# A change to a kernel

A Trainium2 kernel in Tile. Each change is traced through the code before it is run; then its result is given, and at the end why.

## The inputs

From the reference program:

~~~python
D_MODEL = 2048
BATCH = 1
SEQ = 256
DEPTH = 1
CHUNK = 64
N_META = 16
D_MIX = D_MODEL
ATTN_WIDTH = D_MIX // 2
N_DIFF_HEADS = 8
DIFF_HEAD_DIM = ATTN_WIDTH // (2 * N_DIFF_HEADS)
V_HEAD_DIM = 2 * DIFF_HEAD_DIM
ROT_DIM = DIFF_HEAD_DIM // 4
ROPE_THETA = 500000.0
Q_BLOCK = 128
SSD_WIDTH = D_MIX - ATTN_WIDTH
SSD_HEAD_DIM = 64
N_SSD_HEADS = SSD_WIDTH // SSD_HEAD_DIM
N_SSD_GROUPS = 2
HEADS_PER_GROUP = N_SSD_HEADS // N_SSD_GROUPS
D_STATE = 128
CONV_WIDTH = 4
CONV_DIM = SSD_WIDTH + 2 * N_SSD_GROUPS * D_STATE
D_FF = 5632
EPS = 1e-6
IN_PROJ_DIM = 3 * ATTN_WIDTH + SSD_WIDTH + CONV_DIM + N_SSD_HEADS
kernel_name = "hymba_diffattn_ssd_macaron_block"
_first_inputs = setup_inputs
~~~

The reference program's inputs, by name, type and shape:

~~~text
x: float32 [1, 256, 2048]
meta_tokens: float32 [16, 2048]
ffn1_norm: float32 [1, 2048]
ffn1_w_gate: float32 [1, 2048, 5632]
ffn1_w_up: float32 [1, 2048, 5632]
ffn1_w_down: float32 [1, 5632, 2048]
mix_norm: float32 [1, 2048]
w_in: float32 [1, 2048, 5648]
q_norm: float32 [1, 64]
k_norm: float32 [1, 64]
lambda_q1: float32 [1, 64]
lambda_k1: float32 [1, 64]
lambda_q2: float32 [1, 64]
lambda_k2: float32 [1, 64]
attn_out_norm: float32 [1, 128]
conv_w: float32 [1, 4, 1536]
conv_b: float32 [1, 1536]
dt_bias: float32 [1, 16]
a_log: float32 [1, 16]
d_skip: float32 [1, 16]
ssd_norm: float32 [1, 1024]
w_out: float32 [1, 2048, 2048]
ffn2_norm: float32 [1, 2048]
ffn2_w_gate: float32 [1, 2048, 5632]
ffn2_w_up: float32 [1, 2048, 5632]
ffn2_w_down: float32 [1, 5632, 2048]
~~~

## The kernel

This version passes the check below.

~~~python
import math
from collections import deque
from contextlib import ExitStack
import concourse.bass as bass
import concourse.tile as tile
from concourse import mybir
from concourse._compat import with_exitstack
F32 = mybir.dt.float32
F32R = mybir.dt.float32r
BF16 = mybir.dt.bfloat16
I32 = mybir.dt.int32
AF = mybir.ActivationFunctionType
ALU = mybir.AluOpType
AX = mybir.AxisListType
P = 128
D = 2048
KC = D // P
SEQ = 256
META = 16
T = SEQ + META
CHUNK = 64
DFF = 5632
NF = DFF // P
SWEEPS = ((0, 24), (24, NF))
EPS = 1e-6
ROOT_MAX = 1.8446743e19
NH = 8
HD = 64
NSH = 16
LAM_INIT = 0.8 - 0.6 * math.exp(-0.3 * 0)
ROPE_THETA = 500000.0
ROT = 16
RAW_BUFS = 5
HL_BUFS = 4
STEP = 1.5
WARM = 12
C_ID, C_Z, C_TRI, C_COS, C_SIN, C_SCAN, C_N = 0, 128, 160, 288, 560, 832, 1104
R_MIX, R_F2, R_SSD, R_CW, R_CB, R_AN, R_QN, R_KN, R_DS, R_DT, R_AL, R_LAM, R_N = (
    0, 16, 32, 40, 88, 100, 101, 102, 103, 111, 127, 143, 399)
OQ, OK, OV, OZ, OX = 0, 1024, 2048, 3072, 4096
def _plan():
    plan = []
    def add(name, k0, k1, col, kk=2, cols=512):
        plan.extend((name, k * P, kk, col, cols) for k in range(k0, k1, kk))
    def ffn(i):
        for fa, fb in SWEEPS:
            for f in range(fa, fb, 4):
                add(f"ffn{i}_w_gate", 0, KC, f * P)
                add(f"ffn{i}_w_up", 0, KC, f * P)
            for dg in range(4):
                add(f"ffn{i}_w_down", fa, fb, dg * 512)
    ffn(1)
    for g in range(3):
        add("w_in", 0, KC, OX + g * 512)
    for o in (OZ, OK, OQ, OV):
        add("w_in", 0, KC, o)
        add("w_in", 0, KC, o + 512)
    for k0 in (8, 0):
        for dg in range(4):
            add("w_out", k0, k0 + 8, dg * 512)
    ffn(2)
    return plan
TT = ((0, P), (P, P), (2 * P, T - 2 * P))
@with_exitstack
def hymba_block(ctx: ExitStack, tc: tile.TileContext, h0, pars, consts, dtw, wts, out):
    nc = tc.nc
    cp = ctx.enter_context(tc.tile_pool(name="cp", bufs=1))
    wp = ctx.enter_context(tc.tile_pool(name="wp", bufs=3))
    up = ctx.enter_context(tc.tile_pool(name="up", bufs=14))
    sp = ctx.enter_context(tc.tile_pool(name="sp", bufs=2))
    acc_pool = ctx.enter_context(tc.tile_pool(name="acc", bufs=5, space=bass.MemoryType.PSUM))
    ps_pool = ctx.enter_context(tc.tile_pool(name="ps", bufs=3, space=bass.MemoryType.PSUM))
    dp = ctx.enter_context(tc.tile_pool(name="dp", bufs=1, space=bass.MemoryType.DRAM))
    uid = [0]
    def nm(s):
        uid[0] += 1
        return f"{s}_{uid[0]}"
    n_acc = [0]
    def acc_tile():
        n_acc[0] += 1
        return acc_pool.tile([P, 512], F32, tag=f"acc{n_acc[0] % 5}", name=nm("acc"), bufs=1)
    def ps_tile():
        return ps_pool.tile([P, 512], F32, tag="ps", name=nm("ps"))
    def slot(shape, dt=F32):
        return up.tile(shape, dt, tag="u", name=nm("u"))
    class Lazy(dict):
        def __init__(self, shape, dt=F32):
            self.args = shape, dt
        def __missing__(self, i):
            self[i] = slot(*self.args)
            return self[i]
    def tmp(tag, shape, bufs=2, dt=F32):
        return sp.tile(shape, dt, tag=tag, name=nm(tag), bufs=bufs)
    def row_tmp(n=T, m=P):
        return tmp("t", [P, T + 4], 8)[0:m, 0:n]
    def bc(ap, shape):
        return ap.to_broadcast(shape)
    plan = [(kk, cols) for _, _, kk, _, cols in _plan()]
    W = {"raw": 0, "split": 0, "use": 0, "ahead": 1, "raws": {}, "tiles": {}}
    def load_raw(upto):
        while W["raw"] < min(upto, len(plan)):
            i = W["raw"]
            kk, cols = plan[i]
            raw = wp.tile([P, kk, cols], F32, tag="raw", name=nm("raw"), bufs=RAW_BUFS)
            nc.sync.dma_start(raw, wts[i].rearrange("p (k c) -> p k c", k=kk))
            W["raws"][W["raw"]] = raw
            W["raw"] += 1
    def split(upto):
        while W["split"] < min(upto, len(plan)):
            i = W["split"]
            load_raw(i + 1)
            raw = W["raws"].pop(i)
            kk, cols = plan[i]
            hi = wp.tile([P, kk, cols], F32R, tag="hi", name=nm("hi"), bufs=HL_BUFS)
            nc.scalar.copy(hi, raw)
            lo = wp.tile([P, kk, cols], F32R, tag="lo", name=nm("lo"), bufs=HL_BUFS)
            nc.vector.tensor_tensor(lo, raw, hi.bitcast(F32), ALU.subtract)
            W["tiles"][i] = hi, lo
            W["split"] += 1
    def wtile():
        i = W["use"]
        W["use"] += 1
        load_raw(i + RAW_BUFS)
        split(i + 1 + W["ahead"])
        return W["tiles"].pop(i)
    bg = deque()
    nop = lambda: None
    done = set()
    credit = [0.0]
    def later(cost, fn, *args, label=None):
        bg.append((cost, lambda: fn(*args), label))
    def later_first(cost, fn, *args):
        bg.appendleft((cost, lambda: fn(*args), None))
    def run_one():
        cost, fn, label = bg.popleft()
        fn()
        if label:
            done.add(label)
        return cost
    def step():
        credit[0] = min(credit[0] + STEP, 2 * STEP)
        while bg and credit[0] > 0:
            credit[0] -= run_one()
    def need(label):
        while label not in done:
            run_one()
    def mm3(ps, st_hi, st_lo, mv_hi, mv_lo, first, last):
        close_run(nc.tensor.matmul(ps, st_hi, mv_hi, start=first, stop=False))
        nc.tensor.matmul(ps, st_hi, mv_lo, start=False, stop=False)
        nc.tensor.matmul(ps, st_lo, mv_hi, start=False, stop=last)
    def mm2(ps, st_hi, st_lo, mv, first, last):
        close_run(nc.tensor.matmul(ps, st_hi, mv, start=first, stop=False))
        nc.tensor.matmul(ps[:, SEQ:2 * SEQ], st_lo, mv[:, 0, :], start=False, stop=last)
    run_open = [False]
    def pe(ins):
        tc.keep_in_program_order(ins)
        run_open[0] = True
    def close_run(ins):
        if run_open[0]:
            tc.keep_in_program_order(ins)
            run_open[0] = False
    def project(t0):
        accs = [acc_tile() for _ in range(4)]
        for kt in range(KC // 2):
            hi, lo = wtile()
            for c in range(4):
                for k in range(2):
                    kc = 2 * kt + k
                    w = hi[:, k, c * P:(c + 1) * P], lo[:, k, c * P:(c + 1) * P]
                    if t0:
                        mm2(accs[c], *w, y[:, kc, :, t0:T], kc == 0, kc == KC - 1)
                    else:
                        mm3(accs[c][:, 0:T], *w, yh[:, kc, :], yl[:, kc, :], kc == 0, kc == KC - 1)
            step()
        return accs if t0 else [a[:, 0:T] for a in accs]
    def join(dst, ps):
        nc.scalar.copy(dst, ps[:, SEQ:2 * SEQ])
        nc.vector.tensor_tensor(dst, ps[:, 0:SEQ], dst, ALU.add)
    ones = cp.tile([P, P], F32, name="ones")
    nc.vector.memset(ones, 1.0)
    hx = cp.tile([P, KC + KC * T], F32, name="hx")
    pf1 = hx[:, 0:KC]
    hflat = hx[:, KC:]
    hT = hflat.rearrange("p (k t) -> p k t", k=KC)
    for i in range(KC // 2):
        a, b_ = (KC + 2 * T * i) * (i > 0), KC + 2 * T * (i + 1)
        nc.sync.dma_start(hx[:, a:b_], h0[:, a:b_])
        load_raw(min(i + 1, RAW_BUFS))
    cst = cp.tile([P, C_TRI], F32, name="cst")
    nc.gpsimd.dma_start(cst, consts[:, 0:C_TRI])
    ident = cst[:, C_ID:C_ID + P]
    zsel = cst[:, C_Z:C_Z + 32]
    pcol = cp.tile([P, R_N], F32, name="pcol")
    nc.gpsimd.dma_start(pcol, pars)
    dsk = pcol[:, R_DS:R_DS + 8]
    lam_in = pcol[:, R_LAM:R_N].rearrange("p (i d) -> p i d", i=4)
    warm = ps_tile()
    for _ in range(WARM):
        nc.tensor.matmul(warm[:, 0:P], ones, ones, start=True, stop=True)
    wcol = cp.tile([P, 1], F32, name="wcol")
    nc.scalar.copy(wcol, ones[:, 0:1])
    def pc(i):
        return pcol[:, i:i + 1]
    y = cp.tile([P, KC, 2, T], F32R, name="y")
    yh, yl = y[:, :, 0, :], y[:, :, 1, :]
    ssq = cp.tile([P, T], F32, name="ssq")
    rm = cp.tile([P, T], F32, name="rm")
    def new_y(kc, wcol, t0, sums):
        h = hT[:, kc, t0:T]
        nc.scalar.activation(yh[:, kc, t0:T], h, AF.Copy, scale=pc(wcol + kc))
        nc.vector.scalar_tensor_tensor(yl[:, kc, t0:T], h, pc(wcol + kc), yh[:, kc, t0:T].bitcast(F32),
                                       ALU.mult, ALU.subtract)
        if sums and kc == 0:
            nc.scalar.activation(ssq[:, t0:T], h, AF.Square)
        elif sums:
            q = row_tmp(T - t0)
            nc.scalar.activation(q, h, AF.Square)
            nc.vector.tensor_tensor(ssq[:, t0:T], ssq[:, t0:T], q, ALU.add)
    def rsqrt(v, s, r):
        nc.vector.tensor_scalar(s.bitcast(I32), v.bitcast(I32), 1, None, ALU.logical_shift_right)
        nc.vector.tensor_scalar(r.bitcast(I32), s.bitcast(I32), -1.0, 1597463007.0, ALU.mult, ALU.add)
        nc.vector.tensor_scalar(v, v, -0.5, None, ALU.mult)
        for _ in range(3):
            nc.vector.tensor_tensor(s, r, v, ALU.mult)
            nc.vector.tensor_tensor(s, s, r, ALU.mult)
            nc.vector.scalar_tensor_tensor(r, s, 1.5, r, ALU.add, ALU.mult)
    def rstd_of(v, width, r):
        nc.vector.tensor_scalar(v, v, 1.0 / width, EPS, ALU.mult, ALU.add)
        rsqrt(v, tmp("rc", [P, 5])[:, 0:v.shape[1]], r)
    def spread(r, spans, dst, label=None, first=False):
        ds = []
        for i, (t0, n) in enumerate(spans):
            d = row_tmp(n, n)
            nc.vector.tensor_scalar(d, ident[0:n, 0:n], r[0:n, i:i + 1], None, ALU.mult)
            ds.append(d)
        def finish():
            ps = ps_tile()
            for d, (t0, n) in zip(ds, spans):
                nc.tensor.matmul(ps[:, t0:t0 + n], ones[0:n, :], d, start=True, stop=True)
            nc.scalar.copy(dst, ps[:, 0:dst.shape[1]])
        bg.appendleft((0.7, finish, label))
        bg.appendleft((1.5, nop, None))
    def col_sums(s, spans, v):
        ps = ps_tile()
        for i, (t0, n) in enumerate(spans):
            nc.tensor.matmul(ps[0:n, 2 * i:2 * i + 2], s[:, t0:t0 + n], ones[:, 0:2], start=True, stop=True)
        for i, (t0, n) in enumerate(spans):
            nc.vector.tensor_copy(v[0:n, i:i + 1], ps[0:n, 2 * i:2 * i + 1])
    def y_piece(i):
        for kc in (2 * i, 2 * i + 1):
            h, w = hT[:, kc, :], pf1[:, kc:kc + 1]
            nc.scalar.activation(yh[:, kc, :], h, AF.Copy, scale=w)
            nc.vector.scalar_tensor_tensor(yl[:, kc, :], h, w, yh[:, kc, :].bitcast(F32), ALU.mult, ALU.subtract)
    def square(kc):
        if kc == 0:
            tc.keep_in_program_order(nc.scalar.activation(ssq, hT[:, kc, :], AF.Square))
        else:
            q = row_tmp()
            tc.keep_in_program_order(nc.scalar.activation(q, hT[:, kc, :], AF.Square))
            nc.vector.tensor_tensor(ssq, ssq, q, ALU.add)
    rmv, rmc = (cp.tile([P, 5], F32, name=n) for n in ("rmv", "rmc"))
    def norm_a(spans):
        nc.vector.memset(rmv, 1.0)
        col_sums(ssq, spans, rmv)
    def norm_b():
        rstd_of(rmv, float(D), rmc)
    ZT = ((0, P), (P, P))
    y_piece(0)
    y_piece(1)
    for i in range(2, KC // 2):
        later(1.5, y_piece, i)
    for kc in range(0, KC, 4):
        later(1.5, lambda kc=kc: [square(k) for k in range(kc, kc + 4)])
    later(1.5, nop)
    later(1.5, norm_a, TT)
    later(1.5, norm_b)
    later(1.5, lambda: spread(rmc, TT, rm, "rm1"))
    def ffn(t0, evac):
        n = T - t0
        for si, (fa, fb) in enumerate(SWEEPS):
            gs = []
            for f in range(fa, fb, 4):
                pg = project(t0)
                sg = slot([P, 4, n])
                early = W["ahead"] == 1
                W["ahead"] = HL_BUFS - 1
                if t0:
                    for c in range(4):
                        join(sg[:, c, :], pg[c])
                        pg[c] = sg[:, c, :]
                for c in range(4):
                    if early:
                        nc.scalar.copy(sg[:, c, :], pg[c])
                    else:
                        nc.vector.tensor_tensor(sg[:, c, :], pg[c], rm[:, t0:T], ALU.mult)
                        nc.scalar.activation(sg[:, c, :], sg[:, c, :], AF.Silu)
                pu = project(t0)
                if early:
                    need("rm1")
                    for c in range(4):
                        nc.vector.tensor_tensor(sg[:, c, :], sg[:, c, :], rm, ALU.mult)
                        nc.scalar.activation(sg[:, c, :], sg[:, c, :], AF.Silu)
                gh, gl = slot([P, 4, n], F32R), slot([P, 4, n], F32R)
                if t0:
                    us = [row_tmp(SEQ) for _ in range(4)]
                    for c in range(4):
                        join(us[c], pu[c])
                    pu = us
                for c in range(4):
                    nc.vector.tensor_tensor(sg[:, c, :], pu[c], sg[:, c, :], ALU.mult)
                    nc.scalar.copy(gh[:, c, :], sg[:, c, :])
                    nc.vector.tensor_tensor(gl[:, c, :], sg[:, c, :], gh[:, c, :].bitcast(F32), ALU.subtract)
                gs.append((gh, gl))
            evac(si, fa, fb, gs)
    def evac1(si, fa, fb, gs):
        for dg in range(4):
            accs = [acc_tile() for _ in range(4)]
            for f in range(fa, fb, 2):
                hi, lo = wtile()
                gh, gl = gs[(f - fa) // 4]
                for c in range(4):
                    for k in range(2):
                        j = (f - fa) % 4 + k
                        mm3(accs[c][:, 0:T], hi[:, k, c * P:(c + 1) * P], lo[:, k, c * P:(c + 1) * P],
                            gh[:, j, :], gl[:, j, :], f + k == fa, f + k == fb - 1)
            ts = []
            for c in range(4):
                t = row_tmp()
                nc.vector.scalar_tensor_tensor(t, accs[c][:, 0:T], 0.5, rm, ALU.mult, ALU.mult)
                ts.append(t)
            for c in range(4):
                kc = dg * 4 + c
                nc.vector.tensor_tensor(hT[:, kc, :], hT[:, kc, :], ts[c], ALU.add)
                if si == 1:
                    new_y(kc, R_MIX, 0, True)
    ffn(0, evac1)
    mc = slot([P, C_N - C_TRI])
    nc.gpsimd.dma_start(mc, consts[:, C_TRI:C_N])
    tri = mc[:, 0:P]
    cos_t = mc[:, C_COS - C_TRI:C_COS - C_TRI + T]
    sin_t = mc[:, C_SIN - C_TRI:C_SIN - C_TRI + T]
    scan_m = mc[0:NSH, C_SCAN - C_TRI:C_SCAN - C_TRI + T]
    def small(name, n=1):
        return cp.tile([P, n], F32, name=name)
    ls, nlam, il, leps, lthr, an8 = small("ls", 2), small("nlam"), small("il"), small("leps"), small("lthr"), small("an8")
    ea = small("ea", NSH)
    lamv = small("lamv", 2)
    shuf = [i ^ 8 for i in range(32)]
    def small_params():
        lp = lam_in[:, 0::2, :]
        tc.keep_in_program_order(nc.vector.tensor_tensor(lp, lp, lam_in[:, 1::2, :], ALU.mult))
        nc.vector.reduce_sum(ls, lp, axis=AX.X)
        nc.scalar.activation(ls, ls, AF.Exp)
        tc.keep_in_program_order(nc.scalar.activation(ea, pcol[:, R_AL:R_AL + NSH], AF.Exp))
        nc.vector.tensor_tensor(nlam, ls[:, 0:1], ls[:, 1:2], ALU.subtract)
        nc.vector.tensor_scalar(nlam, nlam, LAM_INIT, -1.0, ALU.add, ALU.mult)
        nc.vector.scalar_tensor_tensor(il, nlam, -1.0, nlam, ALU.mult, ALU.max)
        nc.vector.tensor_scalar(il, il, 1.0, None, ALU.max)
        nc.vector.reciprocal(il, il)
        nc.vector.tensor_tensor(nlam, nlam, il, ALU.mult)
        nc.vector.tensor_copy(lamv[:, 0:1], il)
        nc.vector.tensor_copy(lamv[:, 1:2], nlam)
        nc.vector.tensor_scalar(leps, il, il, EPS, ALU.mult, ALU.mult)
        nc.vector.tensor_scalar(leps, leps, 1e-37, None, ALU.max)
        nc.vector.tensor_scalar(lthr, il, ROOT_MAX, None, ALU.mult)
        nc.vector.tensor_tensor(lthr, lthr, lthr, ALU.mult)
        tc.keep_in_program_order(nc.vector.tensor_scalar(an8, pc(R_AN), 1.0 - LAM_INIT, None, ALU.mult))
    later(1.5, nop)
    later(1.0, norm_a, TT + ((META, P), (META + P, P)))
    later(1.0, norm_b)
    later(0.7, lambda: spread(rmc, TT, rm, "rm"))
    later(1.0, small_params)
    st = {"A": {}}
    dcol = cp.tile([P, 3, NSH], F32, name="dcol")
    dacol = cp.tile([P, 3, NSH], F32, name="dacol")
    a64 = cp.tile([NSH, T], F32, name="a64")
    brow = cp.tile([P, T], F32, name="brow")
    bcol = cp.tile([P, 3, P], F32, name="bcol")
    nc.gpsimd.memset(bcol[:, 2, :], 0.0)
    ends = [META - 1 + CHUNK * i for i in range(5)]
    def dt_1():
        ps = ps_tile()
        for i, (t0, n) in enumerate(TT):
            nc.tensor.transpose(ps[0:n, i * P:(i + 1) * P], dt_r[:, t0:t0 + n], ident)
        nc.vector.memset(dcol, 0.0)
        for i, (t0, n) in enumerate(TT):
            part = ps[0:n, i * P:(i + 1) * P].rearrange("p (q h) -> p h q", q=4)[:, 0:NSH, :]
            nc.vector.reduce_sum(dcol[0:n, i, :], part, axis=AX.X)
            nc.vector.tensor_tensor(dcol[0:n, i, :], dcol[0:n, i, :], pcol[0:n, R_DT:R_DT + NSH], ALU.add)
    def dt_2():
        sh = [P, 3, NSH]
        e, m, q = tmp("de", sh, 1), tmp("dm", sh, 1), tmp("dq", sh, 1)
        v = dcol
        nc.vector.scalar_tensor_tensor(e, v, -1.0, v, ALU.mult, ALU.max)
        nc.scalar.activation(e, e, AF.Exp, scale=-1.0)
        nc.vector.tensor_scalar(m, e, 2.0, None, ALU.add)
        nc.vector.reciprocal(m, m)
        nc.vector.tensor_tensor(e, e, m, ALU.mult)
        nc.vector.tensor_tensor(m, e, e, ALU.mult)
        nc.vector.tensor_scalar(v, v, 0.0, None, ALU.max)
        nc.vector.tensor_scalar(q, m, 1.0 / 15.0, None, ALU.mult)
        for k in (13.0, 11.0, 9.0, 7.0, 5.0, 3.0):
            nc.vector.scalar_tensor_tensor(q, q, 1.0 / k, m, ALU.add, ALU.mult)
        nc.vector.scalar_tensor_tensor(q, q, 1.0, e, ALU.add, ALU.mult)
        nc.vector.scalar_tensor_tensor(v, q, 2.0, v, ALU.mult, ALU.add)
        nc.vector.scalar_tensor_tensor(dacol, v, -1.0, bc(ea.unsqueeze(1), sh), ALU.mult, ALU.mult)
    def dt_3():
        ps = ps_tile()
        for i, (t0, n) in enumerate(TT):
            nc.tensor.transpose(ps[0:NSH, t0:t0 + n], dacol[0:n, i, :], ident[0:n, 0:n])
        nc.vector.tensor_tensor_scan(a64, scan_m, ps[0:NSH, 0:T], 0.0, ALU.mult, ALU.add)
        a_d = dp.tile([NSH, SEQ], F32, name="a_d")
        nc.gpsimd.dma_start(a_d, a64[:, META:T])
        st["a_d"] = a_d
    def dt_4():
        r, na = row_tmp(T, NSH), row_tmp(T, NSH)
        nc.vector.tensor_scalar(r[:, 0:META], a64[:, 0:META], -1.0, a64[:, 15:16], ALU.mult, ALU.add)
        for c in range(1, 4):
            lo_ = META + (c - 1) * CHUNK
            nc.vector.tensor_scalar(r[:, lo_:lo_ + CHUNK], a64[:, lo_:lo_ + CHUNK], -1.0,
                                    a64[:, ends[c]:ends[c] + 1], ALU.mult, ALU.add)
        nc.vector.tensor_scalar(na, a64, -1.0, None, ALU.mult)
        nc.gpsimd.memset(brow, -1e30)
        for c in range(1, 5):
            row = brow[32 * (c - 1):32 * (c - 1) + NSH, :]
            s0 = META + (c - 1) * CHUNK
            nc.vector.tensor_copy(row[:, s0:s0 + CHUNK], na[:, s0:s0 + CHUNK])
            if c > 1:
                s00 = s0 - CHUNK
                e = a64[:, ends[c - 1]:ends[c - 1] + 1]
                prev = brow[32 * (c - 2):32 * (c - 2) + NSH, :]
                nc.vector.tensor_scalar(row[:, 0:s00], prev[:, 0:s00], e, None, ALU.add)
                nc.vector.tensor_copy(row[:, s00:s0], r[:, s00:s0])
            else:
                nc.vector.tensor_copy(row[:, 0:s0], r[:, 0:s0])
    def dt_5():
        ps = ps_tile()
        for i, (t0, n) in enumerate(TT):
            nc.tensor.transpose(ps[0:n, i * P:(i + 1) * P], brow[:, t0:t0 + n], ident)
        nc.scalar.copy(bcol[:, 0:2, :].rearrange("p a b -> p (a b)"), ps[:, 0:2 * P])
        nc.scalar.copy(bcol[0:16, 2, :], ps[0:16, 2 * P:3 * P])
    def load_A(q):
        t = slot([P, 4, SEQ])
        nc.gpsimd.dma_start(t, st["a_d"][4 * q:4 * q + 4, :].partition_broadcast(P))
        st["A"][q] = t
    wdt = row_tmp(KC * NSH + 16)
    dt_r = row_tmp()
    def dt_w():
        nc.gpsimd.dma_start(wdt, dtw)
        w = wdt[:, 0:KC * NSH].rearrange("p (k h) -> p k h", h=NSH)
        nc.vector.tensor_tensor(w, w, bc(pcol[:, R_MIX:R_MIX + KC].unsqueeze(2), [P, KC, NSH]), ALU.mult)
    def dt_mm():
        ps = ps_tile()
        for kc in range(KC):
            i = kc % 4
            nc.tensor.matmul(ps[32 * i:32 * i + 32, 0:T], wdt[:, kc * NSH:kc * NSH + 32], hT[:, kc, :],
                             start=kc < 4, stop=kc >= KC - 4)
        nc.vector.tensor_tensor(dt_r, ps[:, 0:T], rm, ALU.mult)
    dt_w()
    later(1.0, dt_mm)
    later(0.7, dt_1)
    later(2.0, dt_2)
    later(0.7, nop)
    later(0.7, dt_3)
    later(2.0, dt_4)
    later(0.7, dt_5)
    xs = Lazy([P, 4, T])
    def conv_a(ps):
        xp = tmp("t", [P, T + 4], 8)
        nc.gpsimd.memset(xp[:, 0:3], 0.0)
        nc.vector.tensor_tensor(xp[:, 3:3 + T], ps, rm, ALU.mult)
        return xp
    def conv_b_(xp, ch):
        c = row_tmp()
        nc.scalar.activation(c, xp[:, 0:T], AF.Copy, scale=pc(R_CW + ch))
        for k in range(1, 4):
            nc.vector.scalar_tensor_tensor(c, xp[:, k:k + T], pc(R_CW + 12 * k + ch), c, ALU.mult, ALU.add)
        nc.scalar.activation(xs[ch // 4][:, ch % 4, :], c, AF.Silu, bias=pc(R_CB + ch))
    for g in range(3):
        pj = project(0)
        need("rm")
        xps = [conv_a(p) for p in pj]
        for c in range(4):
            later(1.35, conv_b_, xps[c], 4 * g + c, label=f"conv{4 * g + c}")
    Xd = Lazy([P, 1024])
    later(0.1, lambda: nc.gpsimd.memset(Xd[2], 0.0))
    def x_step(c):
        ps = ps_tile()
        src = xs[c // 4][:, c % 4, :]
        for i, (t0, n) in enumerate(TT):
            nc.tensor.transpose(ps[0:n, i * P:(i + 1) * P], src[:, t0:t0 + n], ident)
        for i, (t0, n) in enumerate(TT):
            nc.vector.tensor_tensor(Xd[i][0:n, c * P:(c + 1) * P].rearrange("p (h e) -> p h e", h=2),
                                    ps[0:n, i * P:(i + 1) * P].rearrange("p (h e) -> p h e", h=2),
                                    bc(dcol[0:n, i, 2 * c:2 * c + 2].unsqueeze(2), [n, 2, 64]), ALU.mult)
    S = [cp.tile([P, 416], F32, name=f"S_{g}") for g in range(2)]
    def cb_step(g):
        B, C = xs[2][:, g, :], xs[2][:, 2 + g, :]
        ps = ps_tile()
        nc.tensor.matmul(ps[:, 0:256], B[:, 0:P], C[:, META:T], start=True, stop=True)
        nc.tensor.matmul(ps[:, 256:400], B[:, P:2 * P], C[:, P:T], start=True, stop=True)
        nc.tensor.matmul(ps[0:16, 400:416], B[:, 2 * P:T], C[:, 2 * P:T], start=True, stop=True)
        nc.gpsimd.memset(S[g][:, 400:416], 0.0)
        nc.scalar.copy(S[g][:, 0:400], ps[:, 0:400])
        nc.vector.tensor_tensor(S[g][:, 0:P - META], ps[:, 0:P - META], tri[:, META:P], ALU.mult)
        nc.vector.tensor_tensor(S[g][:, 256:384], ps[:, 256:384], tri, ALU.mult)
        nc.vector.tensor_tensor(S[g][0:16, 400:416], ps[0:16, 400:416], tri[0:16, 0:16], ALU.mult)
    es = {}
    def ssd_exp(c):
        for h in (2 * c, 2 * c + 1):
            A = st["A"][h // 4][:, h % 4, :]
            def b(i, n, ch):
                return bcol[0:n, i, 32 * (ch - 1) + h:32 * (ch - 1) + h + 1]
            e = tmp("se", [P, 416], 4)
            for i, n, ch, o, l, k in ((0, P, 1, 0, 0, 64), (0, P, 2, 64, 64, 64), (1, P, 2, 256, 112, 16),
                                      (1, P, 3, 272, 128, 64), (1, P, 4, 336, 192, 64), (2, P, 4, 400, 240, 16)):
                nc.vector.tensor_scalar(e[0:n, o:o + k], A[0:n, l:l + k], b(i, n, ch), 0.0, ALU.add, ALU.min)
            for ch in (3, 4):
                l = (ch - 1) * CHUNK
                nc.scalar.activation(e[:, l:l + CHUNK], A[:, l:l + CHUNK], AF.Exp, bias=b(0, P, ch))
            nc.scalar.activation(e[:, 0:P], e[:, 0:P], AF.Exp)
            nc.scalar.activation(e[:, 256:416], e[:, 256:416], AF.Exp)
            nc.vector.tensor_tensor(e, e, S[h // 8], ALU.mult)
            es[h] = e
    def ssd_mm(c):
        py = ps_tile()
        for i, n, o, l in ((0, P, 0, 0), (1, P, 256, 112), (2, P, 400, 240)):
            for j in range(2):
                h = 2 * c + j
                nc.tensor.matmul(py[j * 64:(j + 1) * 64, l:SEQ], Xd[i][0:n, h * 64:(h + 1) * 64],
                                 es[h][0:n, o:o + SEQ - l], start=i == 0, stop=i == 2)
        y = xs[c // 4][:, c % 4, META:T]
        nc.vector.scalar_tensor_tensor(y, y, dsk[:, c:c + 1], py[:, 0:SEQ], ALU.mult, ALU.add)
    later(0.7, cb_step, 0)
    later(0.7, cb_step, 1)
    for c in range(8):
        later(0.6, x_step, c)
    later(0.1, lambda: (load_A(0), load_A(1)))
    kT = Lazy([P, 4, T])
    qz0, qz1 = Lazy([P, 4, SEQ]), Lazy([P, 4, SEQ])
    def qk_evac(pj, g, dst, wi):
        sqs = []
        if wi == 0:
            for s in range(2):
                nc.gpsimd.memset(dst[s][g][(1 - s) * HD:(2 - s) * HD, :, :], 0.0)
            ts = [row_tmp(SEQ) for _ in range(4)]
            for c in range(4):
                join(ts[c], pj[c])
            pj = ts
        for c in range(4):
            p = pj[c]
            sq = row_tmp(p.shape[1])
            nc.scalar.activation(sq, p, AF.Square)
            if wi == 0:
                nc.scalar.activation(dst[0][g][0:HD, c, :], p[0:HD, :], AF.Copy, scale=pc(R_QN)[0:HD])
                nc.vector.tensor_scalar(dst[1][g][HD:P, c, :], p[HD:P, :], pc(R_QN)[HD:P], None, ALU.mult)
            else:
                nc.vector.tensor_scalar(dst[0][g][:, c, :], p, pc(R_KN), None, ALU.mult)
            sqs.append(sq)
        return sqs
    def qk_stat(sqs):
        ps = ps_tile()
        n = sqs[0].shape[1]
        for c, sq in enumerate(sqs):
            nc.tensor.matmul(ps[32 * c:32 * c + 32, 0:n], zsel, sq, start=True, stop=True)
        rows = row_tmp(n)
        nc.scalar.copy(rows, ps[:, 0:n])
        return rows
    def qk_turn(rows, g, spans, stat):
        ps = ps_tile()
        for i, (t0, n) in enumerate(spans):
            nc.tensor.transpose(ps[0:n, i * P:(i + 1) * P], rows[:, t0:t0 + n], ident)
        for i, (t0, n) in enumerate(spans):
            nc.vector.tensor_copy(stat[0:n, i, 8 * g:8 * g + 8].rearrange("p (h s) -> p h s", s=2),
                                  ps[0:n, i * P:(i + 1) * P].rearrange("p (h s) -> p h s", s=32)[:, :, 0:2])
    def rope_in(dst, g, n):
        d = dp.tile([2, ROT, 4, T], F32, name=nm("rope"))
        a = row_tmp(n)
        for half in range(2):
            nc.gpsimd.dma_start(d[half][:, :, 0:n], dst[half][g][half * HD:half * HD + ROT, :, :])
        for half in range(2):
            nc.gpsimd.dma_start(a[half * HD:(half + 1) * HD, :],
                                d[half].rearrange("r c t -> c r t")[:, :, 0:n])
        return a
    def rope(a, dst, g, t0):
        n = T - t0
        b_ = row_tmp(n)
        nc.vector.stream_shuffle(b_, a, shuf)
        nc.vector.tensor_tensor(b_, b_, sin_t[:, t0:T], ALU.mult)
        nc.vector.tensor_tensor(a, a, cos_t[:, t0:T], ALU.mult)
        nc.vector.tensor_tensor(a, a, b_, ALU.add)
        d = dp.tile([P, T], F32, name=nm("roped"))
        nc.gpsimd.dma_start(d[:, 0:n], a)
        for half in range(2):
            nc.gpsimd.dma_start(dst[half][g][half * HD:half * HD + ROT, :, :],
                                d[half * HD:(half + 1) * HD, 0:n].rearrange("(c r) t -> r c t", c=4))
    kst, qst = cp.tile([P, 3, 16], F32, name="kst"), cp.tile([P, 2, 16], F32, name="qst")
    rq = cp.tile([P, 2, 16], F32, name="rq")
    def head_rstd(stat, r, cols, scale):
        k = len(cols)
        s_ = tmp("hs", [P, 3, 16], 1)[:, 0:k, :]
        for i, c in enumerate(cols):
            nc.vector.tensor_scalar(stat[:, i, :], stat[:, i, :], rmc[:, c:c + 1], rmc[:, c:c + 1], ALU.mult, ALU.mult)
        nc.vector.tensor_scalar(stat, stat, 1.0 / HD, EPS, ALU.mult, ALU.add)
        rsqrt(stat, s_, r)
        for i, c in enumerate(cols):
            nc.vector.tensor_scalar(r[:, i, :], r[:, i, :], rmc[:, c:c + 1], scale, ALU.mult, ALU.mult)
    def k_rstd():
        r = tmp("kr", [P, 3, 16], 1)
        head_rstd(kst, r, (0, 1, 2), 1.0)
        st["kr"] = r
    def k_rows():
        ps = ps_tile()
        for i, (t0, n) in enumerate(TT):
            nc.tensor.transpose(ps[0:16, t0:t0 + n], st["kr"][0:n, i, :], ident[0:n, 0:n])
        rows = row_tmp(T, 16)
        nc.scalar.copy(rows, ps[0:16, 0:T])
        d = dp.tile([16, T], F32, name="k_d")
        nc.gpsimd.dma_start(d, rows)
        for g in range(2):
            t = slot([P, 4, T])
            for half in range(2):
                nc.gpsimd.dma_start(
                    t[half * HD:(half + 1) * HD, :, :],
                    d.rearrange("(h two) t -> two h t", two=2)[half, 4 * g:4 * g + 4, :].partition_broadcast(HD))
            st["kb", g] = t
    def k_scale(g):
        nc.vector.tensor_tensor(kT[g], kT[g], st["kb", g], ALU.mult)
    ws, wT = {}, {}
    def scores(h, j):
        kw = 144 if j == 0 else T
        w = tmp("sw", [P, 2, T], 3)
        mx, sm = tmp("mx", [P, 2]), tmp("sm", [P, 2], 3)
        if j == 0:
            both = ps_tile()[:, 0:2 * kw].rearrange("p (s k) -> p s k", s=2)
            pss = [both[:, s, :] for s in range(2)]
        else:
            pss = [ps_tile()[:, 0:kw] for _ in range(2)]
        for s in range(2):
            pe(nc.tensor.matmul(pss[s], (qz0, qz1)[s][h // 4][:, h % 4, j * P:(j + 1) * P], kT[h // 4][:, h % 4, 0:kw],
                                start=True, stop=True))
        if j == 0:
            nc.vector.memset(both[0:64, :, kw - 64:kw], -1e30)
            nc.vector.reduce_max(mx, both, axis=AX.X)
        else:
            for s in range(2):
                nc.vector.memset(pss[s][0:64, kw - 64:kw], -1e30)
                nc.vector.reduce_max(mx[:, s:s + 1], pss[s], axis=AX.X)
        nc.vector.scalar_tensor_tensor(mx, mx, -1.0, rq[:, j, 2 * h:2 * h + 2], ALU.mult, ALU.mult)
        for s in range(2):
            nc.scalar.activation(w[:, s, 0:kw], pss[s], AF.Exp, bias=mx[:, s:s + 1],
                                 scale=rq[:, j, 2 * h + s:2 * h + s + 1], accum_out=sm[:, s:s + 1])
        nc.vector.reciprocal(sm, sm)
        nc.vector.tensor_tensor(sm, sm, lamv, ALU.mult)
        nc.scalar.activation(w[:, 1, 0:kw], w[:, 1, 0:kw], AF.Copy, scale=sm[:, 1:2])
        nc.vector.scalar_tensor_tensor(w[:, 0, 0:kw], w[:, 0, 0:kw], sm[:, 0:1], w[:, 1, 0:kw], ALU.mult, ALU.add)
        ws[h, j] = w
    wts_ = [[cp.tile([P, 256 + P * j], F32, name=f"wt{j}{i}") for i in range(2)] for j in range(2)]
    for t in wts_[0] + wts_[1]:
        nc.gpsimd.memset(t[:, -P:], 0.0)
    def turn(h, j):
        w = ws.pop((h, j))
        pt = ps_tile()
        n = 1 + j
        t = wts_[j][h % 2]
        for i in range(n):
            pe(nc.tensor.transpose(pt[:, i * P:(i + 1) * P], w[:, 0, i * P:(i + 1) * P], ident))
        pe(nc.tensor.transpose(pt[0:16, n * P:(n + 1) * P], w[:, 0, n * P:n * P + 16], ident))
        nc.scalar.copy(t[:, 0:n * P], pt[:, 0:n * P])
        nc.scalar.copy(t[0:16, n * P:(n + 1) * P], pt[0:16, n * P:(n + 1) * P])
        wT[h, j] = t
    V = Lazy([P, 1024])
    def v_zero():
        nc.gpsimd.memset(V[2], 0.0)
    def v_copy(pj):
        ts = []
        for c in range(4):
            t = row_tmp()
            nc.scalar.copy(t, pj[c])
            ts.append(t)
        return ts
    def v_turn(t, ch):
        ps = ps_tile()
        for i, (t0, n) in enumerate(TT):
            pe(nc.tensor.transpose(ps[0:n, i * P:(i + 1) * P], t[:, t0:t0 + n], ident))
        for i, (t0, n) in enumerate(TT):
            nc.scalar.activation(V[i][0:n, ch * P:(ch + 1) * P], ps[0:n, i * P:(i + 1) * P], AF.Copy,
                                 scale=rmc[0:n, i:i + 1])
    O = Lazy([P, 2, 4, P])
    osq = cp.tile([P, 2, 2, 4], F32, name="osq")
    orr = cp.tile([P, 8], F32, name="orr")
    ofin = cp.tile([P, 8], F32, name="ofin")
    def values(h):
        ps = ps_tile()
        v = slice(h * P, (h + 1) * P)
        t0, t1 = wT.pop((h, 0)), wT.pop((h, 1))
        pe(nc.tensor.matmul(ps[:, 0:P], t0[:, 0:P], V[0][:, v], start=True, stop=False))
        pe(nc.tensor.matmul(ps[:, 0:P], t0[:, P:2 * P], V[1][:, v], start=False, stop=True))
        pe(nc.tensor.matmul(ps[:, P:2 * P], t1[:, 0:P], V[0][:, v], start=True, stop=False))
        pe(nc.tensor.matmul(ps[:, P:2 * P], t1[:, P:2 * P], V[1][:, v], start=False, stop=False))
        pe(nc.tensor.matmul(ps[:, P:2 * P], t1[:, 2 * P:3 * P], V[2][:, v], start=False, stop=True))
        g, c = h // 4, h % 4
        for j in range(2):
            sq = row_tmp(P)
            nc.scalar.activation(sq, ps[:, j * P:(j + 1) * P], AF.Square, accum_out=osq[:, g, j, c:c + 1])
        nc.scalar.copy(O[g][:, :, c, :], ps[:, 0:2 * P].rearrange("p (j v) -> p j v", j=2))
    def o_norm(g):
        f = osq[:, g].rearrange("p a b -> p (a b)")
        nc.vector.tensor_scalar(ofin, f, lthr, None, ALU.is_le)
        nc.vector.tensor_scalar(f, f, 1.0 / P, leps, ALU.mult, ALU.add)
        rsqrt(f, tmp("os", [P, 8], 1), orr)
        nc.vector.tensor_tensor(orr, orr, ofin, ALU.mult)
        for j in range(2):
            for c in range(4):
                nc.scalar.activation(O[g][:, j, c, :], O[g][:, j, c, :], AF.Copy, scale=orr[:, 4 * j + c:4 * j + c + 1])
    oo = Lazy([P, 2, 2, SEQ], F32R)
    def o_turn(h):
        ps = ps_tile()
        g, c = h // 4, h % 4
        for j in range(2):
            pe(nc.tensor.transpose(ps[:, j * P:(j + 1) * P], O[g][:, j, c, :], ident))
        a, b_ = oo[h // 2][:, h % 2, 0, :], oo[h // 2][:, h % 2, 1, :]
        nc.scalar.activation(a, ps[:, 0:SEQ], AF.Copy, scale=an8)
        nc.vector.scalar_tensor_tensor(b_, ps[:, 0:SEQ], an8, a.bitcast(F32), ALU.mult, ALU.subtract)
    def run(*fns):
        for fn in fns:
            fn()
    def attend(g, ts):
        vt = [lambda c=c: v_turn(ts[c], 4 * g + c) for c in range(4)]
        if g == 1:
            later(0.6, run, *vt[0:3])
            later(0.2, run, vt[3])
        for h in range(4 * g, 4 * g + 4 + 2 * g):
            for j in range(2):
                fns = []
                if h < 8:
                    fns.append(lambda h=h, j=j: scores(h, j))
                if 1 <= h < 9:
                    fns.append(lambda h=h, j=j: turn(h - 1, j))
                if j == 0 and h >= 2:
                    fns.append(lambda h=h: values(h - 2))
                if h == 0:
                    fns += vt[0:2] if j == 0 else vt[2:3]
                if h == 1 and j == 0:
                    fns += vt[3:4]
                if fns:
                    later(1.45 if h < 8 else 0.5, run, *fns)
            if h in (5, 9):
                later(2.0, o_norm, h // 8)
                for p in range(2):
                    o = 4 * (h // 8) + 2 * p
                    later(0.9, run, lambda o=o: o_turn(o), lambda o=o: o_turn(o + 1), label=f"o{o + 1}")
    zz = Lazy([P, 2, 2, SEQ], F32R)
    zss = cp.tile([P, SEQ], F32, name="zss")
    zs = Lazy([P, 4, SEQ])
    def z_a(ch):
        t = zs[ch // 4][:, ch % 4, :]
        nc.vector.tensor_tensor(t, t, rm[:, META:T], ALU.mult)
        nc.scalar.activation(t, t, AF.Silu)
    def z_b(ch):
        g, c = ch // 4, ch % 4
        t = zs[g][:, c, :]
        nc.vector.tensor_tensor(t, t, xs[g][:, c, META:T], ALU.mult)
        a, b_ = zz[ch // 2][:, ch % 2, 0, :], zz[ch // 2][:, ch % 2, 1, :]
        nc.scalar.activation(a, t, AF.Copy, scale=pc(R_SSD + ch))
        nc.vector.scalar_tensor_tensor(b_, t, pc(R_SSD + ch), a.bitcast(F32), ALU.mult, ALU.subtract)
        if ch == 0:
            nc.scalar.activation(zss, t, AF.Square)
        else:
            nc.scalar.activation(t, t, AF.Square)
            nc.vector.tensor_tensor(zss, zss, t, ALU.add)
    for g in range(2):
        pj = project(META)
        for c in range(4):
            join(zs[g][:, c, :], pj[c])
        for c in range(4):
            z_a(4 * g + c)
    later(2.4, ssd_exp, 0)
    for c in range(8):
        if c < 7:
            later(2.4, ssd_exp, c + 1)
        later(0.45, ssd_mm, c, label=f"ssd{c}")
        if c % 2 and c // 2 + 2 < 4:
            later(0.0, load_A, c // 2 + 2)
    for c in range(8):
        later(1.2, z_b, c, label=f"z{c}")
    nc.vector.memset(kst, 1.0)
    for dst, stat, spans, t0, wi in (((kT, kT), kst, TT, 0, 1), ((qz0, qz1), qst, ZT, META, 0)):
        for g in range(2):
            pj = project(t0)
            sqs = qk_evac(pj, g, dst, wi)
            a = rope_in(dst, g, T - t0)
            later(1.0, nop)
            later(0.7, lambda sqs=sqs, g=g, spans=spans, stat=stat: later_first(0.7, qk_turn, qk_stat(sqs), g, spans, stat))
            later(1.5, rope, a, dst, g, t0)
        if t0 == 0:
            later(1.0, k_rstd)
            later(0.3, nop)
            later(0.7, k_rows)
            later(1.2, k_scale, 0)
            later(1.2, k_scale, 1)
        else:
            later(1.0, head_rstd, qst, rq, (3, 4), HD ** -0.5)
    for g in range(2):
        pj = project(0)
        need("z7")
        if g == 0:
            v_zero()
        attend(g, v_copy(pj))
    rz = cp.tile([P, SEQ], F32, name="rz")
    zv, zr = small("zv", 2), small("zr", 2)
    def w_out_part(src):
        accs = [acc_tile() for _ in range(4)]
        for kt in range(4):
            hi, lo = wtile()
            for c in range(4):
                for k in range(2):
                    i = 2 * kt + k
                    mm2(accs[c], hi[:, k, c * P:(c + 1) * P], lo[:, k, c * P:(c + 1) * P],
                        src[i // 2][:, i % 2], i == 0, i == 7)
            step()
        return accs
    bg.appendleft((1.0, lambda: (col_sums(zss, ZT, zv), rstd_of(zv, 1024.0, zr)), None))
    bg.insert(1, (0.7, lambda: spread(zr, ZT, rz, "rz"), None))
    for dg in range(4):
        accs = w_out_part(zz)
        need("rz")
        ts = []
        for c in range(4):
            t = row_tmp(SEQ)
            join(t, accs[c])
            ts.append(t)
        for t in ts:
            nc.vector.tensor_tensor(t, t, rz, ALU.mult)
        for c in range(4):
            h = hT[:, 4 * dg + c, META:T]
            nc.vector.tensor_tensor(h, h, ts[c], ALU.add)
    need("o7")
    for dg in range(4):
        accs = w_out_part(oo)
        for c in range(4):
            h = hT[:, 4 * dg + c, META:T]
            for k in range(2):
                nc.vector.tensor_tensor(h, h, accs[c][:, k * SEQ:(k + 1) * SEQ], ALU.add)
        for c in range(4):
            new_y(4 * dg + c, R_F2, META, False)
    htok = [hflat[:, 4 * T * i:4 * T * i + 2 * 512].rearrange("p (j d) -> p j d", j=2) for i in range(4)]
    hsum = cp.tile([P, 2, 4], F32, name="hsum")
    r2v, r2c = small("r2v", 2), small("r2c", 2)
    def turn_back(dg):
        pss = [ps_tile() for _ in range(2)]
        for j in range(2):
            for c in range(4):
                nc.tensor.transpose(pss[j][:, c * P:(c + 1) * P],
                                    hT[:, 4 * dg + c, META + j * P:META + (j + 1) * P], ident)
        for j in range(2):
            nc.scalar.copy(htok[dg][:, j, :], pss[j])
            sq = tmp("sw", [P, 2, T], 3).rearrange("p a b -> p (a b)")[:, 0:512]
            nc.scalar.activation(sq, pss[j], AF.Square, accum_out=hsum[:, j, dg:dg + 1])
    def r2_step():
        nc.vector.reduce_sum(r2v, hsum, axis=AX.X)
        rstd_of(r2v, float(D), r2c)
        spread(r2c, ZT, rm[:, META:T])
        nc.vector.tensor_scalar(r2c, r2c, 0.5, None, ALU.mult)
    for dg in range(4):
        later(1.5, turn_back, dg)
    later(1.5, r2_step)
    of = out.rearrange("b (j p) d -> p (b j) d", p=P)
    def evac2(si, fa, fb, gs):
        for dg in range(4):
            accs = [acc_tile() for _ in range(2)]
            for f in range(fa, fb, 2):
                hi, lo = wtile()
                gh, gl = gs[(f - fa) // 4]
                for j in range(2):
                    for k in range(2):
                        i = (f - fa) % 4 + k
                        a, b_ = gh[:, i, j * P:(j + 1) * P], gl[:, i, j * P:(j + 1) * P]
                        first, last = f + k == fa, f + k == fb - 1
                        nc.tensor.matmul(accs[j], a, hi[:, k, :], start=first, stop=False)
                        nc.tensor.matmul(accs[j], b_, hi[:, k, :], start=False, stop=False)
                        nc.tensor.matmul(accs[j], a, lo[:, k, :], start=False, stop=last)
            for j in range(2):
                h = htok[dg][:, j, :]
                nc.vector.scalar_tensor_tensor(h, accs[j], r2c[:, j:j + 1], h, ALU.mult, ALU.add)
                if si == 1:
                    nc.scalar.dma_start(of[:, j, dg * 512:(dg + 1) * 512], h)
    ffn(META, evac2)
def _constants():
    import numpy as np
    c = np.zeros((P, C_N), np.float32)
    c[:, C_ID:C_ID + P] = np.eye(P, dtype=np.float32)
    c[:, C_TRI:C_TRI + P] = np.triu(np.ones((P, P), np.float32))
    inv = np.power(np.float32(ROPE_THETA), -np.arange(0, ROT, 2, dtype=np.float32) / np.float32(ROT))
    ang = (np.arange(T, dtype=np.float32)[:, None] * inv[None, :]).astype(np.float32)
    cs, sn = np.cos(ang).astype(np.float32).T, np.sin(ang).astype(np.float32).T
    for o in range(0, P, ROT):
        c[o:o + 8, C_COS:C_COS + T] = cs
        c[o + 8:o + 16, C_COS:C_COS + T] = cs
        c[o:o + 8, C_SIN:C_SIN + T] = -sn
        c[o + 8:o + 16, C_SIN:C_SIN + T] = sn
    c[0:HD, C_Z] = 1.0
    c[HD:P, C_Z + 1] = 1.0
    c[:, C_SCAN:C_SCAN + T] = 1.0
    c[:, [C_SCAN + t for t in range(0, T) if t == 0 or (t >= META and (t - META) % CHUNK == 0)]] = 0.0
    return c
def _layout(inputs):
    import numpy as np
    def cols(name):
        v = np.asarray(inputs[name]).reshape(-1, P)
        return v.T
    def rows(name):
        v = np.asarray(inputs[name]).reshape(1, -1)
        return np.broadcast_to(v, (P, v.size))
    def halves(name):
        return np.concatenate([np.asarray(inputs[name]).reshape(-1, 1)] * 2)
    h = np.concatenate([np.asarray(inputs["meta_tokens"]), np.asarray(inputs["x"])[0]])
    h = h.T.reshape(KC, P, T).transpose(1, 0, 2).reshape(P, KC * T)
    skip = np.repeat(np.asarray(inputs["d_skip"]).reshape(8, 2).T, HD, axis=0)
    weights = {n: np.asarray(inputs[n])[0] for n in ("ffn1_w_gate", "ffn1_w_up", "ffn1_w_down", "w_in", "w_out",
                                                    "ffn2_w_gate", "ffn2_w_up", "ffn2_w_down")}
    plan = _plan()
    wts = np.empty((len(plan), P, 1024), np.float32)
    for t, (name, k, kk, c, n) in zip(wts, plan):
        t.reshape(P, kk, n)[:] = weights[name][k:k + kk * P, c:c + n].reshape(kk, P, n).transpose(1, 0, 2)
    dtw = weights["w_in"][:, 5632:].reshape(KC, P, NSH).transpose(1, 0, 2).reshape(P, KC * NSH)
    return {
        "h0": np.concatenate([cols("ffn1_norm"), h], axis=1),
        "pars": np.concatenate(
            [cols("mix_norm"), cols("ffn2_norm"), cols("ssd_norm"), cols("conv_w"), cols("conv_b"),
             cols("attn_out_norm"), halves("q_norm"), halves("k_norm"), skip, rows("dt_bias"), rows("a_log"),
             rows("lambda_q1"), rows("lambda_k1"), rows("lambda_q2"), rows("lambda_k2")], axis=1),
        "consts": _constants(),
        "dtw": np.concatenate([dtw, np.zeros((P, 16), np.float32)], axis=1),
        "wts": wts,
    }
_OUTS = [((1, SEQ, D), 'float32')]
def kernel(**inputs):
    import numpy as _np
    import concourse.bacc as _bacc
    import concourse.tile as _tile
    from concourse import mybir as _mybir
    from concourse.bass_utils import run_bass_kernel_spmd as _run
    nc = _bacc.Bacc("TRN2", target_bir_lowering=False, num_devices=1)
    given = _layout(inputs)
    arrays, args = {}, []
    for name, a in given.items():
        a = _np.ascontiguousarray(a)
        arrays[f"in_{name}_dram"] = a
        args.append(nc.dram_tensor(f"in_{name}_dram", a.shape, _mybir.dt.from_np(a.dtype), kind="ExternalInput").ap())
    for i, (shape, dtype) in enumerate(_OUTS):
        dt = _mybir.dt.from_np(_np.dtype(dtype))
        args.append(nc.dram_tensor(f"out_{i}_dram", shape, dt, kind="ExternalOutput").ap())
    with _tile.TileContext(nc) as tc:
        hymba_block(tc, *args)
    r = _run(nc, [arrays], core_ids=[0])
    got = tuple(r.results[0][f"out_{i}_dram"] for i in range(len(_OUTS)))
    return got[0]
~~~

## The check

Each version is built for the chip and then run in the instruction-level simulator with its race detector on. The run must end, and the outputs must be finite and agree with the reference within bounds. A version can fail by a data race, a semaphore race, a deadlock, NaN or inf, wrong values, a read of memory that it has not written, or a refusal by the build. The simulator fills memory that was never written with NaN and refuses most reads of bytes that still belong to an earlier tile. Tile gives a tile its slot at its first write; tiles of one tag take their slots in the order in which the code first writes them, while other ready work may be reordered; a deadlock over slots is found when the kernel is built.

## Change 1, to the kernel above

~~~diff
--- before.py
+++ after.py
@@ -227,10 +227,10 @@
     def rstd_of(v, width, r):
         nc.vector.tensor_scalar(v, v, 1.0 / width, EPS, ALU.mult, ALU.add)
         rsqrt(v, tmp("rc", [P, 5])[:, 0:v.shape[1]], r)
-    def spread(r, spans, dst, label=None, first=False):
+    def spread(r, spans, dst, label=None, own=False):
         ds = []
         for i, (t0, n) in enumerate(spans):
-            d = row_tmp(n, n)
+            d = (tmp("zd", [P, P], 2) if own else row_tmp(P, P))[0:n, 0:n]
             nc.vector.tensor_scalar(d, ident[0:n, 0:n], r[0:n, i:i + 1], None, ALU.mult)
             ds.append(d)
         def finish():
@@ -758,17 +758,26 @@
         nc.vector.tensor_tensor(t, t, rm[:, META:T], ALU.mult)
         nc.scalar.activation(t, t, AF.Silu)
     def z_b(ch):
-        g, c = ch // 4, ch % 4
-        t = zs[g][:, c, :]
-        nc.vector.tensor_tensor(t, t, xs[g][:, c, META:T], ALU.mult)
+        t = zs[ch // 4][:, ch % 4, :]
+        nc.vector.tensor_tensor(t, t, xs[ch // 4][:, ch % 4, META:T], ALU.mult)
+        zz[ch // 2]
+        if ch == 0:
+            nc.scalar.activation(zss, t, AF.Square)
+        else:
+            q = xs[ch // 4][:, ch % 4, META:T]
+            nc.scalar.activation(q, t, AF.Square)
+            nc.vector.tensor_tensor(zss, zss, q, ALU.add)
+    rz = cp.tile([P, SEQ], F32, name="rz")
+    zv, zr = small("zv", 2), small("zr", 2)
+    def z_norm():
+        col_sums(zss, ZT, zv)
+        rstd_of(zv, 1024.0, zr)
+    def z_c(ch):
+        t = zs[ch // 4][:, ch % 4, :]
+        nc.vector.tensor_tensor(t, t, rz, ALU.mult)
         a, b_ = zz[ch // 2][:, ch % 2, 0, :], zz[ch // 2][:, ch % 2, 1, :]
         nc.scalar.activation(a, t, AF.Copy, scale=pc(R_SSD + ch))
         nc.vector.scalar_tensor_tensor(b_, t, pc(R_SSD + ch), a.bitcast(F32), ALU.mult, ALU.subtract)
-        if ch == 0:
-            nc.scalar.activation(zss, t, AF.Square)
-        else:
-            nc.scalar.activation(t, t, AF.Square)
-            nc.vector.tensor_tensor(zss, zss, t, ALU.add)
     for g in range(2):
         pj = project(META)
         for c in range(4):
@@ -783,11 +792,18 @@
         if c % 2 and c // 2 + 2 < 4:
             later(0.0, load_A, c // 2 + 2)
     for c in range(8):
-        later(1.2, z_b, c, label=f"z{c}")
+        later(0.7, z_b, c)
+    later(1.0, nop)
+    later(1.0, z_norm)
+    later(0.5, lambda: spread(zr, ZT, rz, own=True))
+    for c in range(8):
+        later(0.7, z_c, c, label=f"z{c}")
     nc.vector.memset(kst, 1.0)
     for dst, stat, spans, t0, wi in (((kT, kT), kst, TT, 0, 1), ((qz0, qz1), qst, ZT, META, 0)):
         for g in range(2):
             pj = project(t0)
+            if t0 and g:
+                need("z7")
             sqs = qk_evac(pj, g, dst, wi)
             a = rope_in(dst, g, T - t0)
             later(1.0, nop)
@@ -807,8 +823,6 @@
         if g == 0:
             v_zero()
         attend(g, v_copy(pj))
-    rz = cp.tile([P, SEQ], F32, name="rz")
-    zv, zr = small("zv", 2), small("zr", 2)
     def w_out_part(src):
         accs = [acc_tile() for _ in range(4)]
         for kt in range(4):
@@ -820,21 +834,12 @@
                         src[i // 2][:, i % 2], i == 0, i == 7)
             step()
         return accs
-    bg.appendleft((1.0, lambda: (col_sums(zss, ZT, zv), rstd_of(zv, 1024.0, zr)), None))
-    bg.insert(1, (0.7, lambda: spread(zr, ZT, rz, "rz"), None))
     for dg in range(4):
         accs = w_out_part(zz)
-        need("rz")
-        ts = []
-        for c in range(4):
-            t = row_tmp(SEQ)
-            join(t, accs[c])
-            ts.append(t)
-        for t in ts:
-            nc.vector.tensor_tensor(t, t, rz, ALU.mult)
         for c in range(4):
             h = hT[:, 4 * dg + c, META:T]
-            nc.vector.tensor_tensor(h, h, ts[c], ALU.add)
+            for k in range(2):
+                nc.vector.tensor_tensor(h, h, accs[c][:, k * SEQ:(k + 1) * SEQ], ALU.add)
     need("o7")
     for dg in range(4):
         accs = w_out_part(oo)
~~~

### Trace

1. The diff by hunk.
 - `spread`: parameter `own`; `d` comes from new tag `zd` ([P,P], 2 bufs) or from tag `t`.
 - `z_b`: product in `zs`, square for ch>0 into `xs`, sum in `zss`; `zz[ch // 2]` is only named.
 - `rz`, `zv`, `zr` move up; `z_norm` and `z_c` are new. `z_c` scales `zs` by `rz` and writes `zz`.
 - Queue: eight `z_b` at 0.7, nop 1.0, `z_norm` 1.0, spread 0.5, eight `z_c` at 0.7.
 - `need("z7")` is added in the second Q group.
 - The old `rz` definitions and queue inserts leave; the `w_out` evacuation adds accumulator halves straight into `hT`.

2. Is there SBUF room for `zd`, 2 × 512 = 1024 bytes? Totals in bytes, small tiles rounded up to 32.
 - cp: ones 512, hx 17472, cst 640, pcol 1600, y 34816, ssq and rm 2176, dcol and dacol 384, a64 and brow 2176, bcol 1536, S 3328, wt 5120, zss and rz 2048, the rest about 1200: about 73030.
 - wp: 5×4096 + 8×4096 = 53248. up: 14×4352 = 60928.
 - sp: t 8×1120 = 8960, se 6656, sw 6528, others about 1220: about 23360.
 - The sum is about 210570, plus 1024 gives about 211590. The Trainium skill's SBUF page leaves about 208 KiB = 212992 on trn2. It fits by about 1.4 KB.

3. Are the new values right? RMS scaling by `rz` is per token, and `rz` holds it along the free dim on all partitions. It now multiplies `t` before the hi/lo split rather than after `w_out`, which is the same algebra. In `w_out`, `mm2` gives half 0 = hi·hi + lo·hi and half 1 = hi·lo; both k halves are added into `h`, so the sum is complete. Each VectorE add has one PSUM input, which is legal.

4. Who writes `rz` before `z_c` reads it? `spread` does appendleft of `finish`, then of a nop; both run before the first `z_c`. `zv` is written by `col_sums` on all 128 partitions, columns 0 and 1. `zd` serves two live `d` tiles from two bufs. The read is covered.

5. Is `xs` free as scratch in `z_b`? `t` is multiplied by `xs` first, then `q` overwrites the same slice. `ssd_mm` for that channel, the earlier user, is queued before. Tile orders the overwrite after those reads.

6. The queue costs moved, so where do the items run now? `step()` adds 1.5 with cap 3. The queue is empty when the second Z projection ends: 11.8 units were queued before the first and each projection has eight steps, 12 units. So credit is 3 at the cap, and after n further steps the budget is 1.5n + 1.5. K g0 ends at 13.5, K g1 at 25.5, Q g0 at 37.5.

 Cumulative costs: ssd 8×2.4 + 8×0.45 = 22.8; `z_b` 28.4; nop 29.4; `z_norm` 30.4; spread 30.9; its nop 32.4; `finish` 33.1; `z_c` i starts at 33.1 + 0.7i. `z_c(6)` starts at 37.3 and runs; `z_c(7)` starts at 38.0 and stays queued. K g0's nop would start at 38.7 and its `qk_stat` at 39.7.

 Before the change, ssd plus eight `z_b` at 1.2 came to 32.4. K g0's `qk_stat` started at 33.4, the turn followed, its `rope` started at 34.8, K g1's nop at 36.3 and K g1's `qk_stat` at 37.3. All of these came before Q g0's evacuation. Now none of them does.

7. Does that matter for the `u` slots? At Q g0's evacuation: mc 1, zs[1] 1, zz 4, kT 2, qz 2 = 10 of 14. At Q g1: mc 1, zz 4, kT 2, qz 4, and kb[1] still live = 12. `zz[3]` is first written in `z_c(6)`, before the qz tiles. That tag has room.

8. Does it matter for tag `t`, with 8 slots? First writes in code order are now:
 - K g0: sq0 to sq3, a0 (`rope_in`).
 - K g1: sq0 to sq3, a1.
 - Q g0: ts0 to ts3, sq0 to sq3, a2.
 - only then rows0 (`rows = row_tmp(n)` in `qk_stat`), b_0 (`rope`), and so on.

 `spread` with `own=True` takes nothing from `t`, and the new `z_b` and `z_c` take nothing.

9. Fill the slots. K g0 takes 5 and K g1's first three sq take 3, making 8. K g1's sq3 needs a release. K g0's `qk_stat` matmuls are traced later, but need only the sq tiles, `zsel` and a `ps` tile, whose predecessors in `ps` (ssd, `z_norm`, `finish`) do not touch `t`. Reordering can bring them forward, and K g0's four sq are released. K g1 then takes sq3 and a1: live are a0, four sq and a1 = 6.

10. Q g0 takes ts0 and ts1, making 8. What can free a slot for ts2?
 - ts0: its last readers include `nc.scalar.activation(sq, p, AF.Square)`, whose `sq` is first written after ts2 and ts3. Blocked.
 - a0: released after K g0's `rope`, which needs b_0, later in the `t` order than ts2. Blocked.
 - K g1's sq tiles: released by K g1's `qk_stat`. Its `ps` tile comes after the one of K g0's `qk_turn`, since `later_first` puts the turn directly behind its stat. That turn transposes rows0, a `t` tile ordered behind a2. Blocked.
 - a1: its `rope` needs a later b_ too. Blocked.

 So ts2 waits for slots that only open after later `t` tiles are written, which themselves follow ts2. This is a cycle.

11. Could `need("z7")` break it? It is guarded by `if t0 and g`, so it does nothing for Q g0. At g = 1, z7 is reached, but Q g0's evacuation is already traced. It does not move K g0's stat ahead of ts0 to ts3.

12. Could the old order have had the same cycle? There K g0's rows0 and b_0 stood before ts0 in the `t` order: after its stat, a0 + K g1's five + rows0 + b_0 = 8, all of which can progress. K g1's stat also preceded Q g0. Only the cost shift of 6.3 units removes that.

13. Weighing. Arithmetic, space, the `u` tag and the reads of `rz` close. The `t` tag does not: ts2 of the first Q group can get no slot under any reordering that keeps first writes in order. The scheduler should meet this while the kernel is built, before any value is computed. The forecast is a slot deadlock.

Verdict before the run: it deadlocks (chance of passing: 5 in 100).

### Result

The version deadlocked.

~~~text
DeadlockException: Deadlock detected!
Tile acc_1375_11289 (needed by I-11308, InstMatmult from kernel.py::152) is waiting for a slot of tag 'acc1' of pool 'acc' (bufs=1); all of that tag's slots are held by acc_1327_11008.
Tile hi_1380_11317 (needed by I-11318, InstTensorCopy from kernel.py::115) is waiting for a slot of tag 'hi' of pool 'wp' (bufs=4); all of that tag's slots are held by hi_1352_11163, hi_1355_11194, hi_1358_11222, hi_1377_11292.
Tile raw_1401_11449 (needed by I-11450, InstDMACopy from kernel.py::105) is waiting for a slot of tag 'raw' of pool 'wp' (bufs=5); all of that tag's slots are held by raw_1376_11290, raw_1379_11315, raw_1385_11351, raw_1390_11382, raw_1393_11404.
Tile t_1364_11254 (needed by I-11260, InstTensorCopy from kernel.py::177) is waiting for a slot of tag 't' of pool 'sp' (bufs=8); all of that tag's slots are held by t_1276_10619, t_1318_10987, t_1320_10991, t_1321_10994, t_1322_10997, t_1324_11001, t_1362_11252, t_1363_11253.
If the tiles on a line above must be live at the same time, raise bufs= for their tag or give some of them another tag.
  line 959, in kernel: with _tile.TileContext(nc) as tc:
~~~

## Trying a fix

Step 10 found it: the waiter t_1364 is ts2; t_1276 is a0; t_1318, t_1320, t_1321, t_1322 and t_1324 are the second K group's squares and a1; t_1362 and t_1363 are ts0 and ts1. Both K groups' queued work must precede the first Q evacuation.

~~~diff
--- before.py
+++ after.py
@@ -803,11 +803,11 @@
         for g in range(2):
             pj = project(t0)
-            if t0 and g:
-                need("z7")
+            if t0:
+                need("rope01")
             sqs = qk_evac(pj, g, dst, wi)
             a = rope_in(dst, g, T - t0)
             later(1.0, nop)
             later(0.7, lambda sqs=sqs, g=g, spans=spans, stat=stat: later_first(0.7, qk_turn, qk_stat(sqs), g, spans, stat))
-            later(1.5, rope, a, dst, g, t0)
+            later(1.5, rope, a, dst, g, t0, label=f"rope{t0}{g}")
         if t0 == 0:
             later(1.0, k_rstd)
~~~

The first Q group now drains the queue through z_c(7) and both K ropes, so rows and b_ precede ts0 and every K tile of tag t can be released. At the peak, a0, five second-group tiles, rows0 and b_0 make 8 of 8. No space is added. The second Q project has about 11.5 units for the 8.3 queued. The main risk is a later fault in slots or values that the first one hid; it looks small. Chance of passing: 88 in 100.

The patched version passed the check.

The run confirms that draining the queue through K group 1's `rope` before the first Q evacuation cures the deadlock; the patched version was not run on a chip. "Both K groups' queued work must precede" is too strong: in the passing kernel before the change, K group 1's turn and `rope` came after that evacuation. The patch orders more than needed and gives up their spacing by `nop` items. How much of Q group 0's queued work precedes the second Q evacuation is still set by queue costs alone.

## Why change 1 failed

The rule stated with the check decides: tiles of one tag are first written in code order, so a `t` tile cannot wait for a release that needs a later `t` tile. What protected these lines before the change was only the queue's costs: K group 0's rows and `rope` tiles, and K group 1's stat, happened to be traced before Q group 0's `ts` tiles, and no `need` enforced it.

On a chip. The build stops while the instructions are being ordered, so no program exists and nothing reaches a chip.

The trace in hindsight. The trace's forecast was right. Step 10 decided it, on the budget count of step 6 and the order in step 8. Recounting step 6 gives the same 13.5, 37.5 and 39.7, and step 12's shift of 6.3 units holds.

One detail of step 3 is false: `mm2` accumulates `st_lo` times `mv[:, 0, :]` into `ps[:, SEQ:2 * SEQ]`, so half 0 holds only hi·hi and half 1 holds hi·lo + lo·hi. The sum of both halves is the same, so its conclusion stands and the forecast does not depend on it.

The message lists no `u` tile as waiting, which agrees with step 7. That the tiles fit, as step 2 concludes, is supported by the patched version, which keeps the same tags and passed.

To carry over. When a change adds or reprices items in a cost-driven background queue, recompute which queued items still run before each foreground evacuation. Then list the first writes of the shared tag in that new order, and check that some holder can be released without a later tile of the same tag.
